# A change to a kernel

A Trainium2 kernel in raw Bass. Each change is traced through the code before it is run; then its result is given, and at the end why.

## The inputs

From the reference program:

~~~python
D_MODEL = 1024
BATCH = 1
SEQ = 128
DEPTH = 2
DEC_BATCH = 1
DEC_SEQ = 256
PAST_LEN = 128
GRID_W = 64
EPS = 1e-6
SSD_HEADS = 16
SSD_HEAD_DIM = 64
D_INNER = SSD_HEADS * SSD_HEAD_DIM
SSD_GROUPS = 2
HEADS_PER_GROUP = SSD_HEADS // SSD_GROUPS
SSD_STATE = 128
SSD_CONV = 3
SSD_CHUNK = 128
CONV_CH = D_INNER + 2 * SSD_GROUPS * SSD_STATE
MLA_HEADS = 16
Q_LORA = 384
KV_LORA = 256
QK_NOPE = 64
ROPE_DIM = 32
V_DIM = 64
ROPE_THETA = 10000.0
Q_BLOCK = 128
ATTN_SCALE = (QK_NOPE + ROPE_DIM) ** -0.5
FFT_GROUPS = 4
FFT_GROUP_W = 256
FFT_W = FFT_GROUPS * FFT_GROUP_W
D_FF = 2816
FFN_CONV = 3
N_BRANCH = 3
OFF_XBC = D_INNER
OFF_DT = OFF_XBC + CONV_CH
OFF_QD = OFF_DT + 2 * SSD_HEADS
OFF_KVD = OFF_QD + Q_LORA
OFF_FFT = OFF_KVD + KV_LORA + ROPE_DIM
IN_COLS = OFF_FFT + FFT_W
kernel_name = "hybrid_ssd_mla_fnet_diffusion_step"
~~~

The reference program's inputs, by name, type and shape:

~~~text
x_prompt: float32 [1, 128, 1024]
x_sample: float32 [1, 256, 1024]
cache_ckv: float32 [1, 2, 128, 256]
cache_kpe: float32 [1, 2, 128, 32]
state_ssm: float32 [1, 2, 2, 16, 64, 128]
c: float32 [1, 1024]
c_ctx: float32 [1024]
w_ada: float32 [2, 1024, 6144]
b_ada: float32 [2, 6144]
g_pre_mix: float32 [2, 1024]
g_post_mix: float32 [2, 1024]
g_pre_ffn: float32 [2, 1024]
g_post_ffn: float32 [2, 1024]
w_in: float32 [2, 1024, 4288]
w_gate: float32 [2, 1024, 3072]
b_gate: float32 [2, 3072]
w_o: float32 [2, 1024, 1024]
conv_ssd_w: float32 [2, 3, 1536]
conv_ssd_b: float32 [2, 1536]
dt_bias: float32 [2, 2, 16]
a_log: float32 [2, 2, 16]
d_skip: float32 [2, 16]
g_ssd_norm: float32 [2, 1024]
w_ssd_out: float32 [2, 1024, 1024]
g_q_norm: float32 [2, 384]
w_q_up: float32 [2, 384, 1536]
g_kv_norm: float32 [2, 256]
w_kv_up: float32 [2, 256, 2048]
w_mla_out: float32 [2, 1024, 1024]
w_fft_out: float32 [2, 1024, 1024]
w_up: float32 [2, 1024, 5632]
conv_ffn_w: float32 [2, 3, 5632]
conv_ffn_b: float32 [2, 5632]
w_down: float32 [2, 2816, 1024]
~~~

## The kernel

This version passes the check below. Parts that the changes do not touch are left out, as marked.

~~~python
from contextlib import ExitStack
import numpy as np
import concourse.bass as bass
from concourse import mybir
F32 = mybir.dt.float32
F32R = mybir.dt.float32r
BF16 = mybir.dt.bfloat16
ALU = mybir.AluOpType
ACT = mybir.ActivationFunctionType
AX = mybir.AxisListType
P = 128
LAYERS = 2
CTX, LAT, PAST = 128, 256, 128
T = CTX + LAT
# ... lines 15 to 17 left out
HEADS = 16
HALF = HEADS // 2
HD = 64
STATE = 128
ROPE = 32
# ... lines 23 to 32 left out
CHUNKS = T // P
PROB = 3 * LAT + CTX
RING = 4
AHEAD = 2
STAGES = {}
TILES = 0
for _name, _count in (("proj", 18), ("z", 8), ("out_ssd", 16), ("heads0", 8), ("heads1", 8),
                      ("out_mla", 16), ("f", 8), ("out_fft", 16), ("w_o", 8),
                      ("up0", 22), ("down0", 11), ("up1", 22), ("down1", 11)):
    STAGES[_name] = (TILES, _count)
    TILES += _count
# ... lines 44 to 52 left out
for _name, _count in (("b_ada", 48), ("g_pre_mix", 8), ("g_post_mix", 8), ("g_pre_ffn", 8), ("g_post_ffn", 8),
                      ("b_gate", 24), ("conv_w", 36), ("conv_b", 12), ("ffn_w", 132), ("ffn_b", 44),
                      ("d_skip", 8), ("g_ssd", 8), ("g_q", 3), ("g_kv", 2), ("dt_bias", 32), ("a_log", 32)):
    PARAMS[_name] = (N_PARAMS, _count)
# ... lines 57 to 63 stand in the diff
N_KEPT = CONSTS["dft_ch"][0]
N_DFT = N_CONSTS - N_KEPT
class Signal:
    def __init__(self, sem, per_layer):
        self.sem, self.per_layer = sem, per_layer
    def at(self, layer, n):
# ... lines 70 to 76 stand in the diff
    with ctx:
        def sb(name, shape, dt=F32):
            return ctx.enter_context(nc.sbuf_tensor(name, shape, dt))
        def sem(name):
            return ctx.enter_context(nc.semaphore(name))
        def signal(name, per_layer):
            return Signal(sem(name), per_layer)
        consts = sb("consts", [P, N_KEPT])
        params = sb("params", [P, N_PARAMS])
        raw = sb("raw", [P, RING, 1024])
        w_hi = sb("w_hi", [P, AHEAD, 1024], F32R)
        w_lo = sb("w_lo", [P, AHEAD, 1024], F32R)
        x = sb("x", [P, DB, T])
        cond_pad = sb("cond_pad", [P, DB, 32])
        mod = sb("mod", [P, DB, 2])
        cond = mod
        coef = sb("coef", [P, 6, DB, 2])
        h_hi = sb("h_hi", [P, DB, T], F32R)
        h_lo = sb("h_lo", [P, DB, T], F32R)
        in_hi = sb("in_hi", [P, DB * T + KVB * KEYS + QB * T], F32R)
        in_lo = sb("in_lo", [P, DB * T + KVB * KEYS + QB * T], F32R)
        y_hi, y_lo = (v[:, 0:FF_H * T].rearrange("p (k n) -> p k n", k=FF_H) for v in (in_hi, in_lo))
        kvq_hi, kvq_lo = (v[:, DB * T:] for v in (in_hi, in_lo))
        wide = sb("wide", [P, DB, T])
        mix = sb("mix", [P, DB, T])
        rstd = sb("rstd", [P, T])
        conv = sb("conv", [P, AHEAD, T])
        gate = sb("gate", [P, T])
        root = gate
        gated = sb("gated", [P, T])
        kpe = sb("kpe", [96, KEYS])
        ckv = sb("ckv", [P, KVB, KEYS])
        stat = sb("stat", [P, 8])
        region = sb("region", [P, 12 * 1024])
        def view(at, shape):
            n = int(np.prod(shape))
            v = region[:, at:at + n]
# ... lines 114 to 127 left out
        b_tok = view(4608, [CHUNKS, 256])
        cb = view(5376, [CHUNKS * 2, P])
        kpe_raw = region[:, 6144:6144 + CTX]
        xdt = view(6912, [2, D])
        decay = view(8960, [2 * HALF, P])
# ... lines 133 to 135 left out
        xs_tok = mix[:, :, :].rearrange(tok_major).rearrange("p (c n) -> p c n", c=CHUNKS)
        wide_tok = wide[:, :, :].rearrange(tok_major).rearrange("p (c n) -> p c n", c=CHUNKS)
        ctx_states = wide_tok
        scaled = wide_tok[:, 2, :]
        q_t = view(0, [HALF, T])
        k_t = view(3072, [HALF, KEYS])
        v_tok = view(7168, [4, HALF, HD])
        prob_t = view(9216, [3, PROB])
        prob = [wide[:, :, :].rearrange(tok_major)[:, i * PROB:(i + 1) * PROB] for i in range(2)]
        rot = conv
# ... lines 146 to 153 stand in the diff
        def mod_rows(g):
            if g == 4:
                return region[:, 12032:12032 + 2 * P]
            return dts[:, :, :].rearrange("p a b -> p (a b)")[:, g % 2 * 2 * P:(g % 2 + 1) * 2 * P]
        top, bias, total, share = ([dts[:, 8, 12 * i + 3 * j:12 * i + 3 * j + 3] for i in range(2)] for j in range(4))
# ... lines 159 to 164 stand in the diff
            return consts[:, at:at + n] if at < N_KEPT else dft[:, at - N_KEPT:at - N_KEPT + n]
        def param(name, i=0, n=1):
            at = PARAMS[name][0]
            return params[:, at + i:at + i + n]
        ident = const("ident")
        ones = const("ones")
        tri = [const("tri")[:, 0:P], const("tri")[:, P:2 * P]]
        dft_ch = const("dft_ch").rearrange("p (k n) -> p k n", k=2)
        dft_lat = const("dft_lat").rearrange("p (k s n) -> p k s n", k=2, s=2)
        dft_ctx = const("dft_ctx").rearrange("p (s n) -> p s n", s=2)
        cos, sin = const("cos"), const("sin")
        pick = const("pick")
# ... lines 177 to 186 left out
        taken = signal("taken", TILES)
# ... lines 188 to 225 left out
        transposed = signal("transposed", CHUNKS)
        tok_ready = signal("tok_ready", CHUNKS)
        dt_turned = signal("dt_turned", 1)
# ... lines 229 to 234 stand in the diff
        decay_ready = signal("decay_ready", 4 * CHUNKS)
        weighted = signal("weighted", 4 * CHUNKS)
        y_diag = signal("y_diag", 4 * CHUNKS)
        y_added = signal("y_added", 2 * CHUNKS)
# ... lines 239 to 256 left out
        scored = signal("scored", HEADS)
        maxed = signal("maxed", HEADS)
        bias_made = signal("bias_made", HEADS)
        exped = signal("exped", HEADS)
        share_made = signal("share_made", HEADS)
        evened = signal("evened", HEADS)
        p_turned = signal("p_turned", HEADS)
        p_out = signal("p_out", HEADS)
        o_made = signal("o_made", HEADS // 2)
# ... lines 266 to 272 left out
        ch_made = signal("ch_made", CHUNKS * GROUPS)
        ch_taken = signal("ch_taken", CHUNKS * GROUPS)
# ... lines 275 to 284 left out
        dve_chain = signal("dve_chain", DVE_LINKS)
# ... lines 286 to 313 left out
        def spread(ap, n):
            return ap.unsqueeze(2).broadcast_to([ap.shape[0], ap.shape[1], n])
        def repeat(ap, n):
            return ap.unsqueeze(1).broadcast_to([ap.shape[0], n, ap.shape[1]])
        def dt_turn(pe, L):
            pe.wait_ge(misc_copied.sem, misc_copied.at(L, 1))
            settle(pe, pe_marks)
            for c in range(CHUNKS):
                m = pe.transpose(ps[:, 6, c * 32:(c + 1) * 32], dt_t[:, c * P:(c + 1) * P], ident[0:32, 0:32])
            m.then_inc(dt_turned.sem, 1)
        def cumulate(pe, L):
            pe.wait_ge(dt_ready.sem, dt_ready.at(L, 1))
            dta = dts[:, 1, :].rearrange("p (c d h) -> p c d h", c=CHUNKS, d=2)
# ... lines 327 to 332 stand in the diff
            def turn_tokens(n):
                c, at = TOKEN_ORDER[n]
                at *= 512
                cols = slice(c * P, (c + 1) * P)
                for b in range(10):
                    m = pe.transpose(flat[:, at + b * P:at + (b + 1) * P], xbc[:, b, cols], ident)
                m.then_inc(transposed.sem, 1)
            late_tile(0)
            pe.wait_ge(silu_done.sem, silu_done.at(L, 10))
# ... lines 342 to 347 stand in the diff
            pe.wait_ge(dt_exp.sem, dt_exp.at(L, 2))
            late_tile(2)
            pe.wait_ge(tok_ready.sem, tok_ready.at(L, 1))
            turn_tokens(2)
            late_tile(3)
            def state(n):
                d, c = STATES[n]
                pe.wait_ge(ends_ready.sem, ends_ready.at(L, n + 1))
                pe.wait_ge(tok_ready.sem, tok_ready.at(L, 2 if n == 0 else CHUNKS))
# ... lines 357 to 373 left out
            def chunk_products():
                pe.wait_ge(tok_ready.sem, tok_ready.at(L, CHUNKS))
                pe.wait_ge(silu_done.sem, silu_done.at(L, XBC_B))
                for c in range(CHUNKS):
# ... lines 378 to 389 left out
            pe.wait_ge(taken.sem, taken.at(L, STAGES["proj"][0] + 18 + AHEAD))
            for n in range(1, 4):
                entering(n)
            def rows(u):
                c, g, d = UNITS[u]
                if u >= 2:
                    pe.wait_ge(decay_ready.sem, decay_ready.at(L, u - 1))
                for h in range(HALF):
# ... lines 398 to 408 stand in the diff
            pe.wait_ge(off_ready.sem, off_ready.at(L, 4))
            for c in range(2):
                for b in range(DB):
# ... lines 412 to 420 stand in the diff
                    pe.wait_ge(y_added.sem, y_added.at(L, u // 2 - 3))
                pe.wait_ge(xdt_ready.sem, xdt_ready.at(L, u + 1))
                pe.wait_ge(weighted.sem, weighted.at(L, u + 1))
                for h in range(HALF):
                    half = h % 2 * HD
                    m = pe.matmul(ps[half:half + HD, (u // 2) % 4, h // 2 * P:(h // 2 + 1) * P],
                                  xdt[:, d, (g * HALF + h) * HD:(g * HALF + h + 1) * HD], decay[:, u % 2 * HALF + h, :],
                                  start=(d == 0 and h < 2), stop=(d == 1), skip_group_check=True)
                m.then_inc(y_diag.sem, 1)
        def head_bank(half, t):
            return 2 * ((t - STAGES[f"heads{half}"][0]) % 4)
        def head_tile(pe, L, half, i, product, weights, tile_in):
            t = STAGES[f"heads{half}"][0] + i
# ... lines 434 to 437 left out
            if half and i == 2:
                pe.wait_ge(p_out.sem, p_out.at(L, HALF))
            if half and i == 3:
                pe.wait_ge(y_lo_made.sem, y_lo_made.at(L, DB + HALF // 2))
# ... lines 442 to 445 left out
            elif i < 6:
# ... lines 447 to 449 left out
            else:
                for s in range(KEYS // P):
                    cols = slice(s * P, (s + 1) * P)
                    parts = []
                    for kk in range(KVB):
                        wh, wl = weights(t, 0, n=256, at=kk * 256)
                        parts.append((ckv_hi[:, kk, cols], ckv_lo[:, kk, cols], wh, wl))
                    m = product(ps[:, b + s // 2, (s % 2) * 256:(s % 2 + 1) * 256], parts)
            m.then_inc(used.sem, 1)
        def attention(pe, L, half, tile, done, fill):
            t0 = STAGES[f"heads{half}"][0]
# ... lines 461 to 463 left out
            pe.wait_ge(taken.sem, taken.at(L, t0 + 6 + AHEAD))
# ... lines 465 to 506 left out
            for h in range(HALF):
                if h + 2 < HALF:
                    scores(h + 2)
                if h == 0:
                    pe.wait_ge(taken.sem, taken.at(L, t0 + 8 + AHEAD))
                    pe.wait_ge(v_ready.sem, v_ready.at(L, 2 * half + 2))
                if h == HALF - 2:
                    pe.wait_ge(exped.sem, exped.at(L, base + HALF - 1))
# ... lines 515 to 521 left out
        def fourier(pe, L):
# ... lines 523 to 532 left out
            pe.wait_ge(ch_taken.sem, ch_taken.at(L, CHUNKS * GROUPS))
# ... lines 534 to 552 left out
        UNITS = [(c, g, d) for c in range(CHUNKS) for g in range(2) for d in range(2)]
# ... lines 554 to 593 left out
        def ssd_gates(L, act, refill):
            def body(t, turn, j, k, i, is_gate, buf):
# ... lines 596 to 600 left out
                if is_gate:
                    act.wait_ge(used.sem, used.at(L, t + 1))
                    act.wait_ge(taken.sem, taken.at(L, t + AHEAD))
# ... lines 604 to 606 left out
        def ssd_merge(L, low_weight, link):
            dve = nc.vector
            def body(t, turn, j, k, i, is_gate, buf):
                if is_gate:
                    low_weight(L, t, turn, j)
                    dve.wait_ge(gate_made.sem, gate_made.at(L, i + 1))
                    after(dve).then_inc(taken.sem, 1)
# ... lines 614 to 623 left out
                dve.tensor_tensor(mix[:, i, :], buf, ps[:, 2 * (j % 2), 0:T], ALU.mult).then_inc(taken.sem, 1)
# ... lines 625 to 627 left out
        def gates(L, act, refill, stage, branch):
            def body(t, turn, j, k, i, is_gate):
                refill(L, t, turn, j)
                if is_gate:
                    act.wait_ge(taken.sem, taken.at(L, t + AHEAD))
# ... lines 633 to 674 left out
        def ssd_act(L, act, refill):
# ... lines 676 to 691 left out
            act.activation(dts[:, 7, :], acum_ps[:, 96:192], ACT.Exp).then_inc(dt_exp.sem, 1)
# ... lines 693 to 714 left out
        def attention_act(L, act, refill, half):
            t0 = STAGES[f"heads{half}"][0]
# ... lines 717 to 765 left out
            o_hi(L, base // 2 + HALF // 2 - 1)
# ... lines 767 to 769 left out
        def y_los(L, n, value):
            dve = nc.vector
            for k in range(DB):
                dve.wait_ge(y_hi_made.sem, y_hi_made.at(L, n * DB + k + 1))
                dve.tensor_tensor(y_lo[:, k, :], value(k), y_hi[:, k, :].bitcast(F32), ALU.subtract)\
                   .then_inc(y_lo_made.sem, 1)
        def merge(L, stage, branch):
            dve = nc.vector
            def low_weight(t, j):
                dve.wait_ge(hi_made.sem, hi_made.at(L, t + AHEAD + 1))
                dve.tensor_tensor(w_lo[:, j % AHEAD, :], raw[:, (j + AHEAD) % RING, :],
                                  w_hi[:, j % AHEAD, :].bitcast(F32), ALU.subtract).then_inc(lo_made.sem, 1)
            def body(t, turn, j, k, i, is_gate):
                if is_gate:
                    low_weight(t, j)
                    dve.wait_ge(gate_made.sem, gate_made.at(L, i + branch * DB + 1))
                    after(dve).then_inc(taken.sem, 1)
                    return
                dve.wait_ge(used.sem, used.at(L, t + 1))
                bank = ps[:, 2 * (j % 2), 0:T]
                dve.wait_ge(mixed.sem, mixed.at(L, i + (1 + (branch - 1) * DB)))
                dve.tensor_tensor(gated[:, :], gate[:, :], bank, ALU.mult).then_inc(taken.sem, 1)
                dve.wait_ge(taken.sem, taken.at(L, t + 1 + AHEAD))
# ... lines 793 to 795 left out
        def per_chunk(ap):
            return ap.rearrange("p (c n) -> p c n", c=CHUNKS)
        def dt_magnitude(L, dve, link):
            dt, mag = dts[:, 0, :], dts[:, 2, :]
            dve.wait_ge(dt_in.sem, dt_in.at(L, 1))
            link(L, dve.tensor_tensor(per_chunk(dt), per_chunk(dt), repeat(param("dt_bias", 0, 32), CHUNKS), ALU.add))
            link(L, dve.tensor_scalar(mag, dt, -1.0, None, ALU.mult))
            dve.tensor_tensor(mag, mag, dt, ALU.max).then_inc(dt_abs.sem, 1)
        def step_sizes(L, dve, link, part):
            dt, dta, _, e, ea_log, s2 = (dts[:, i, :] for i in range(6))
            poly = dts[:, 8, :]
            if part == 0:
                dve.wait_ge(dt_exp.sem, dt_exp.at(L, 1))
                link(L, dve.tensor_scalar(s2, e, 2.0, None, ALU.add))
# ... lines 810 to 817 stand in the diff
            link(L, dve.scalar_tensor_tensor(out=poly, in0=poly, scalar=1.0, in1=e, op0=ALU.add, op1=ALU.mult))
            link(L, dve.tensor_scalar(dt, dt, 0.0, None, ALU.max))
            link(L, dve.scalar_tensor_tensor(out=dt, in0=poly, scalar=2.0, in1=dt, op0=ALU.mult, op1=ALU.add))
# ... lines 821 to 831 stand in the diff
            for d in range(2):
                m = dve.tensor_copy(acum.rearrange("p (c d h) -> p c d h", c=CHUNKS, d=2)[:, :, d, :],
                                    acum_ps[:, d * 48:(d + 1) * 48].rearrange("p (c h) -> p c h", c=CHUNKS))
# ... lines 835 to 840 stand in the diff
            exp_end, exp_all, poly = (dts[:, i, :] for i in (6, 7, 8))
            dve.wait_ge(dt_exp.sem, dt_exp.at(L, 2))
            def heads(v):
# ... lines 844 to 846 left out
            link(L, dve.tensor_tensor(poly, dt, exp_end, ALU.mult))
            for n, (d, c) in enumerate(STATES):
                if n == 0:
                    dve.wait_ge(tok_ready.sem, tok_ready.at(L, 2))
                if n == 2:
# ... lines 852 to 855 left out
                    dve.wait_ge(tok_ready.sem, tok_ready.at(L, CHUNKS))
# ... lines 857 to 860 left out
                dve.tensor_tensor(heads(x_end[:, n % 2, :]), heads(xs_tok[:, c, :]), at_heads(poly, d, c), ALU.mult)\
# ... lines 862 to 865 left out
            for n, (d, c) in enumerate(ENTERING):
                off = flat[:, 2048 + 1024 * (n % 2):3072 + 1024 * (n % 2)]
                dve.wait_ge(off_made.sem, off_made.at(L, n + 1))
                if n < 2:
                    dve.tensor_tensor(heads(off_tok[:, c - 1, :]), heads(off), at_heads(exp_a, d, c), ALU.mult)\
                       .then_inc(off_ready.sem, 1)
                    link(L, dve.tensor_tensor(heads(h_state[:, d, :]), heads(h_state[:, d, :]), at_heads(exp_all, d, c),
# ... lines 873 to 875 left out
                else:
                    link(L, dve.tensor_tensor(heads(scaled), heads(off), at_heads(exp_a, d, c), ALU.mult))
# ... lines 878 to 909 left out
            for u, (c, g, d) in enumerate(UNITS):
                dve.wait_ge(decay_ready.sem, decay_ready.at(L, u + 1))
                buf = decay[:, u % 2 * HALF:(u % 2 + 1) * HALF, :]
                dve.tensor_tensor(buf, buf, repeat(cb[:, 2 * c + g, :], HALF), ALU.mult).then_inc(weighted.sem, 1)
# ... lines 914 to 922 left out
            dve.wait_ge(y_added.sem, y_added.at(L, 2 * CHUNKS))
        def attention_dve(L, dve, link, split, tick_taken, half):
            t0 = STAGES[f"heads{half}"][0]
            def take(half, i):
# ... lines 927 to 934 left out
                elif i in (1, 3):
# ... lines 936 to 938 left out
                    dve.tensor_tensor(rot[:, 0, :], ps[:, b, 0:T], cos, ALU.mult).then_inc(q_rot.sem, 1)
                    dve.tensor_tensor(rot[:, 1, :], ps[:, b + 1, 0:T], sin, ALU.mult).then_inc(q_rot.sem, 1)
# ... lines 941 to 1008 left out
        def _(pool):
# ... lines 1010 to 1012 left out
            def side_load(L, g):
# ... lines 1014 to 1017 left out
                elif g == 5:
                    pool.wait_ge(y_added.sem, y_added.at(L, 2 * CHUNKS))
# ... lines 1020 to 1042 left out
            for L in range(LAYERS):
# ... lines 1044 to 1064 left out
                pool.tensor_copy(k_t[64:96, :, :], repeat(kpe[64:96, :], HALF)).then_inc(kpe_spread.sem, 1)
                pool.wait_ge(o_made.sem, o_made.at(L, HEADS // 2))
# ... lines 1067 to 1079 left out
        def _(pe):
# ... lines 1081 to 1090 left out
            def tile_in(L, t, ago=2):
                pe.wait_ge(lo_made.sem, lo_made.at(L, t + 1))
                pe.wait_ge(taken.sem, taken.at(L, t + 3 - ago))
            def tile_product(t, j, hi, lo, parts=None, banks=2):
                for kk in range(DB):
                    if parts:
                        pe.wait_ge(parts[0].sem, parts[1] + kk)
# ... lines 1098 to 1108 left out
            def added_sum(L, which):
                pe.wait_ge(added.sem, added.at(L, (which + 1) * (DB - 1)))
                pe.matmul(ps[:, 7, 0:T], ones, mix[:, 0, :], start=True, stop=True).then_inc(sums.sem, 1)
# ... lines 1112 to 1121 left out
            def out_project(L, stage, branch):
                def body(t, turn, j, k):
# ... lines 1124 to 1126 left out
                    first = isinstance(k, int) and k == 1
# ... lines 1128 to 1131 left out
            def side(L, g):
                queue = side_in[SIDE_QUEUE[g]]
                pe.wait_ge(queue.sem, queue.at(L, SIDE_ARRIVED[g]))
                for kk in range(DB // 2):
                    for i in range(SIDE_TILES):
                        if g == 3:
                            tile = side_spare[0][:, i * 1024:(i + 1) * 1024] if i < 3 else side_spare[1]
                        elif g in (4, 5):
# ... lines 1140 to 1145 left out
            def columns(L, g):
# ... lines 1147 to 1150 left out
                for p in range(2):
                    m = pe.matmul(mod_cols[v % 2][:, 8 * (g % 2) + 4 * p:8 * (g % 2) + 4 * p + 4],
                                  mod_rows(g)[:, p * P:(p + 1) * P], pick, start=True, stop=True)
# ... lines 1154 to 1157 left out
            with pe.Fori(0, LAYERS) as L:
# ... lines 1159 to 1167 left out
                t0 = STAGES["proj"][0]
                tile_in(L, t0)
                tile_product(t0, 0, h_hi, h_lo, (h_lo_made, h_lo_made.at(L, 1)), 4)
# ... lines 1171 to 1178 stand in the diff
                    tile_product(t, j, h_hi, h_lo, None, 4)
                lagged(pe, t0 + 1, XBC_B, conv_tile)
                def late_tile(i):
                    t = t0 + 1 + XBC_B + i
# ... lines 1183 to 1188 left out
                pe.wait_ge(y_added.sem, y_added.at(L, 2 * CHUNKS - 1))
                def z_tile(t, turn, j, k):
                    if k == 2:
                        norm_sum(L, 2, latent_squares)
                        norm_sum(L, 3, latent_squares[:, KVB:, :], bank=5)
# ... lines 1194 to 1198 left out
                def ssd_out(t, turn, j, k, i, is_gate, buf):
                    if isinstance(k, int) and k == 1:
                        added_sum(L, 0)
                    tile_in(L, t)
                    first = isinstance(k, int) and k == 2
# ... lines 1204 to 1232 left out
                for half in range(2):
# ... lines 1234 to 1243 left out
                    t0 = STAGES[f"down{half}"][0]
                    own = 5 + half
                    fresh = [b for b in (7, 4, 5, 6) if b != own]
                    ups = [t % 4 for t in range(t0 - 4, t0)]
                    for k in range(FF_H):
# ... lines 1249 to 1259 stand in the diff
                            if k == FF_H - 1 and n < DB - 1:
                                m.then_inc(down_made.sem, 1)
                        m.then_inc(used.sem, 1)
                    m = pe.matmul(ps[0:1, 6, 510:511], ones[:, 0:1], ones[:, 0:1], start=True, stop=True)
                    m.then_inc(down_made.sem, 1)
                pe.wait_ge(down_taken.sem, down_taken.at(L, DB // 2 + DOWN_LAST[1].index(4) + 1))
                columns(L, 11)
                for n in range(DB):
                    pe.wait_ge(squares.sem, squares_at(L, 7, n + 1))
                    pe.matmul(ps[:, 7, 0:T], ones, last_squares[n % 4], start=(n == 0), stop=(n == DB - 1))\
                      .then_inc(last_summed.sem, 1)
        @block.scalar
        def _(act):
            def refill(L, t, turn, j):
                act.wait_ge(used.sem, used.at(L, t + 1))
                nxt = (j + AHEAD) % RING
                act.wait_ge(arrived[nxt].sem, arrived[nxt].at(L, 16 * (turn + (j + AHEAD) // RING + 1)))
                act.activation(w_hi[:, j % AHEAD, :], raw[:, nxt, :], ACT.Copy).then_inc(hi_made.sem, 1)
            def rows(L, g):
                act.wait_ge(side_used.sem, side_used.at(L, g + 3))
                if g > 1:
                    act.wait_ge(cols_made.sem, cols_made.at(L, g - 1))
                act.activation(mod_rows(g), ps[:, 5 + g % 2, 0:2 * P], ACT.Copy).then_inc(rows_out.sem, 1)
# ... lines 1283 to 1315 left out
            with act.Fori(0, LAYERS) as L:
# ... lines 1317 to 1333 left out
                def proj(t, turn, j, k):
                    if isinstance(k, int) and k == 3:
                        act.wait_ge(dt_abs.sem, dt_abs.at(L, 1))
                        act.activation(dts[:, 3, :], dts[:, 2, :], ACT.Exp, scale=-1.0)
                        act.activation(dts[:, 4, 0:32], param("a_log", 0, 32), ACT.Exp).then_inc(dt_exp.sem, 1)
# ... lines 1339 to 1344 left out
                    if isinstance(k, int) and k == 1:
                        act.wait_ge(dt_turned.sem, dt_turned.at(L, 1))
                        act.activation(dts[:, 0, :], ps[:, 6, 0:96], ACT.Copy).then_inc(dt_in.sem, 1)
                t0 = STAGES["proj"][0]
                refill(L, t0, t0 // RING, t0 % RING)
                bank = ps[:, tile_bank(t0, 4), :]
                act.activation(dt_t[:, :], bank[0:32, 0:T], ACT.Copy)
                act.activation(kpe_raw[64:96, :], bank[64:96, 0:CTX], ACT.Copy).then_inc(misc_copied.sem, 1)
# ... lines 1353 to 1356 left out
                def z_tile(t, turn, j, k):
# ... lines 1358 to 1362 left out
                    if k == 0:
                        act.wait_ge(taken.sem, taken.at(L, STAGES["proj"][0] + 18 + AHEAD))
# ... lines 1365 to 1445 left out
                for half in range(2):
# ... lines 1447 to 1467 left out
                    t0 = STAGES[f"down{half}"][0]
# ... lines 1469 to 1486 left out
        def _(dve):
            steps = [0]
            def link(L, ins):
                steps[0] += 1
                ins.then_inc(dve_chain.sem, 1)
                dve.wait_ge(dve_chain.sem, dve_chain.at(L, steps[0]))
            def split(L, t, turn, j):
                dve.wait_ge(hi_made.sem, hi_made.at(L, t + AHEAD + 1))
                dve.tensor_tensor(w_lo[:, j % AHEAD, :], raw[:, (j + AHEAD) % RING, :],
                                  w_hi[:, j % AHEAD, :].bitcast(F32), ALU.subtract).then_inc(lo_made.sem, 1)
            def lo_part(out, value, hi):
                return dve.tensor_tensor(out, value, hi.bitcast(F32), ALU.subtract)
            def tick_taken():
                after(dve).then_inc(taken.sem, 1)
# ... lines 1501 to 1521 left out
            def vector(L, v):
# ... lines 1523 to 1534 left out
                elif kind == 2:
# ... lines 1536 to 1542 left out
            def residual(L, which, signal_):
                times_rstd(L, 0, wide)
                for k in range(DB):
# ... lines 1546 to 1548 left out
                    for s, (lo, hi) in enumerate(SEGS):
# ... lines 1550 to 1553 left out
            def taps(L, n, j, w_name, k, last):
                dve.wait_ge(conv_mid.sem, conv_mid.at(L, n + 1))
                bank, buf = ps[:, tile_bank(j, 4), :], conv[:, j % 2, :]
                for lo, hi in SEGS:
                    m = dve.scalar_tensor_tensor(out=buf[:, lo + 1:hi], in0=bank[:, lo:hi - 1],
# ... lines 1559 to 1562 left out
                for lo, hi in SEGS:
                    m = dve.scalar_tensor_tensor(out=buf[:, lo:hi - 1], in0=bank[:, lo + 1:hi],
# ... lines 1565 to 1569 left out
            for _ in range(2):
                after(dve).then_inc(side_used.sem, 1)
            after(dve).then_inc(caches_free.sem, 1)
            dve.wait_ge(loaded, 48)
# ... lines 1574 to 1582 stand in the diff
                   .then_inc(lo_made.sem, 1)
            for _ in range(AHEAD):
                tick_taken()
            for _ in range(DB):
                after(dve).then_inc(x_ready.sem, 1)
            with dve.Fori(0, LAYERS) as L:
# ... lines 1589 to 1596 left out
                t0 = STAGES["proj"][0]
                dve.wait_ge(misc_copied.sem, misc_copied.at(L, 1))
                bank = ps[:, tile_bank(t0, 4), :]
                dve.tensor_tensor(gated[64:96, :], bank[32:64, 0:T], sin[32:64, :], ALU.mult).then_inc(kpe_ready.sem, 1)
                dve.tensor_tensor(kpe[64:96, 0:T], bank[64:96, 0:T], cos[64:96, :], ALU.mult).then_inc(kpe_ready.sem, 1)
                dve.wait_ge(kpe_ready.sem, kpe_ready.at(L, 2))
                tick_taken()
                split(L, t0, t0 // RING, t0 % RING)
                dve.tensor_tensor(kpe[64:96, 0:T], kpe[64:96, 0:T], gated[64:96, :], ALU.add).then_inc(kpe_ready.sem, 1)
                def conv_tile(t, turn, j, k):
                    split(L, t, turn, j)
                    taps(L, k, j, "conv_w", k, None)
# ... lines 1609 to 1620 stand in the diff
                    into = ckv[:, i, 0:T] if i < KVB else q_raw[i - KVB]
                    dve.wait_ge(used.sem, used.at(L, t + 1))
                    dve.tensor_copy(into, ps[:, LATE_BANKS[i], 0:T]).then_inc(taken.sem, 1)
# ... lines 1624 to 1627 left out
                def y_lo_part(k):
                    dve.wait_ge(y_hi_made.sem, y_hi_made.at(L, k + 1))
                    dve.scalar_tensor_tensor(out=y_lo[:, k, :], in0=wide[:, k, :], scalar=param("g_ssd", k),
                                             in1=y_hi[:, k, :].bitcast(F32), op0=ALU.mult, op1=ALU.subtract)\
                       .then_inc(y_lo_made.sem, 1)
                def z_tile(t, turn, j, k):
# ... lines 1634 to 1643 left out
                    elif k == 3:
# ... lines 1645 to 1650 left out
                    elif k == 4:
                        dve.wait_ge(roots.sem, roots.at(L, 3))
                        link(L, dve.reciprocal(rstd[:, :], gated[:, :]))
                    elif k == 5:
# ... lines 1655 to 1657 left out
                    elif k == 6:
# ... lines 1659 to 1675 left out
                def sums_of_halves(g):
# ... lines 1677 to 1679 left out
                    dve.tensor_tensor(wide[:, 2 * g + 1, :], u, v, ALU.subtract).then_inc(uv_taken.sem, 1)
# ... lines 1681 to 1708 left out
                for half in range(2):
# ... lines 1710 to 1726 left out
                    t0 = STAGES[f"down{half}"][0]
                    for k in range(FF_H):
                        if k < FF_H - 1:
                            split(L, t0 + k, (t0 + k) // RING, (t0 + k) % RING)
                        tick_taken()
                    if half == 0:
                        for n in range(0, DB, 2):
                            b = DOWN_LAST[0][n]
                            dve.wait_ge(down_made.sem, down_made.at(L, n + 1))
                            dve.tensor_copy(wide[:, b, :], ps[:, b, 0:T]).then_inc(down_taken.sem, 1)
                    else:
                        dve.wait_ge(down_taken.sem, down_taken.at(L, DB // 2))
                        dve.wait_ge(down_taken_act.sem, down_taken_act.at(L, DB // 2))
                        for n, b in enumerate(DOWN_LAST[1]):
# ... lines 1741 to 1746 left out
                    t = t0 + FF_H - 1
# ... lines 1748 to 1751 left out
            assert steps[0] == DVE_LINKS, steps
def dft(n, scale):
    i = np.arange(n)
    angle = 2 * np.pi * ((i[:, None] * i[None, :]) % n) / n
    return np.cos(angle) * scale, np.sin(angle) * scale
def rope_swap():
    q = ROPE // 4
    i = np.arange(ROPE)
    second = (i // q) % 2 == 1
    return np.where(second, i - q, i + q), np.where(second, 1.0, -1.0)
def constant_tables():
    out = np.zeros((P, N_CONSTS), np.float32)
    def put(name, value):
        at, n = CONSTS[name]
        out[:, at:at + n] = np.asarray(value, np.float64).reshape(P, n)
    i = np.arange(P)
# ... lines 1768 to 1773 stand in the diff
    c, s = dft(LAT, LAT ** -0.5)
    put("dft_lat", np.stack([c, -s], 1).reshape(2, P, 2, LAT).transpose(1, 0, 2, 3))
    c, s = dft(CTX, CTX ** -0.5)
    put("dft_ctx", np.stack([c, -s], 1))
    quarter = ROPE // 4
    inv = (10000.0 ** (-np.arange(quarter, dtype=np.float32) / quarter)).astype(np.float32)
    t = np.arange(LAT)
    pos = np.stack([t // 64, t % 64]).astype(np.float32)
    f = np.arange(ROPE)
    angle = (pos[f // (2 * quarter)] * inv[f % quarter][:, None]).astype(np.float32).astype(np.float64)
    _, sign = rope_swap()
    cos = np.concatenate([np.ones((ROPE, CTX)), np.cos(angle)], 1)
    sin = np.concatenate([np.zeros((ROPE, CTX)), np.sin(angle) * sign[:, None]], 1)
    put("cos", np.tile(cos, (4, 1)))
    put("sin", np.tile(sin, (4, 1)))
    return out
def pack_weights(w):
    tiles = np.zeros((LAYERS * TILES, P, 1024), np.float32)
    swap, _ = rope_swap()
    n = np.arange(P)
    mirror = (GROUP_W * np.arange(GROUPS)[:, None] + np.concatenate([n, [P], GROUP_W - n[1:]])[None, :]).reshape(-1)
    o_xbc, o_dt, o_q, o_kv, o_f = 1024, 1024 + 1536, 1024 + 1536 + 32, 1024 + 1536 + 32 + QL, \
        1024 + 1536 + 32 + QL + KVL + ROPE
    for layer in range(LAYERS):
        w_in, w_gate, w_up = w["w_in"][layer], w["w_gate"][layer], w["w_up"][layer]
        def put(stage, k, m):
            tile = tiles[layer * TILES + STAGES[stage][0] + k]
            m = m.transpose(1, 0, 2).reshape(P, -1)
            tile[:, :m.shape[1]] = m
        def cols(matrix, at, n=P):
            return matrix[:, at:at + n].reshape(-1, P, n)
        for k in range(XBC_B):
            put("proj", 1 + k, cols(w_in, o_xbc + k * P))
        pe = w_in[:, o_kv + KVL:o_kv + KVL + ROPE]
        put("proj", 0, np.concatenate([w_in[:, o_dt:o_dt + 32], pe[:, swap], pe, pe], 1).reshape(-1, P, P))
        for k in range(KVB):
            put("proj", XBC_B + 1 + k, cols(w_in, o_kv + k * P))
        for k in range(QB):
            put("proj", XBC_B + 1 + KVB + k, cols(w_in, o_q + k * P))
        for k in range(DB):
            put("z", k, cols(w_in, k * P))
            put("f", k, cols(w_in, o_f + k * P))
            put("w_o", k, cols(w["w_o"][layer], k * P))
# ... lines 1817 to 1823 left out
        for half in range(2):
# ... lines 1825 to 1845 left out
def pack_params(w):
    out = np.zeros((LAYERS, P, N_PARAMS), np.float32)
    def put(name, value):
        at, n = PARAMS[name]
        out[:, :, at:at + n] = value.transpose(1, 0, 2)
# ... lines 1851 to 1901 left out
~~~

## The check

Each version is built for the chip and then run in the instruction-level simulator with its race detector on. The run must end, and the outputs must be finite and agree with the reference within bounds. A version can fail by a data race, a semaphore race, a deadlock, NaN or inf, wrong values, a read of memory that it has not written, or a refusal by the build. The simulator fills memory that was never written with NaN and refuses most reads of bytes that still belong to an earlier tile.

## Change 1, to the kernel above

~~~diff
--- before.py
+++ after.py
@@ -57,7 +57,7 @@
     N_PARAMS += _count
 CONSTS = {}
 N_CONSTS = 0
-for _name, _count in (("ident", 128), ("tri", 256), ("ones", 128), ("cos", T), ("sin", T), ("pick", 4), ("dft_ch", 2 * 257),
+for _name, _count in (("ident", 128), ("tri", 256), ("ones", 128), ("cos", T), ("sin", T), ("pick", 4), ("heads", 32), ("dft_ch", 2 * 257),
                       ("dft_lat", 2 * 2 * 256), ("dft_ctx", 2 * 128)):
     CONSTS[_name] = (N_CONSTS, _count)
     N_CONSTS += _count
@@ -70,7 +70,7 @@
         return layer * self.per_layer + n
 NORM_BLOCKS = (DB, KVB, QB, DB, DB, DB, DB)
 DOWN_LAST = ((3, 0, 1, 2, 4, 5, 7, 6), (7, 4, 0, 1, 2, 3, 5, 6))
-DVE_LINKS = 41
+DVE_LINKS = 40
 def build_program(nc, a_x, a_cond, a_state, a_ckv, a_kpe, a_params, a_consts, a_weights, a_ada,
                   o_x, o_ckv, o_kpe, o_state):
     ctx = ExitStack()
@@ -146,8 +146,8 @@
         f_ch = view(0, [CHUNKS, GROUPS, 257])
         dft = view(12288 - N_DFT, [N_DFT])
         dts = sb("dts", [P, 9, CHUNKS * 32])
-        dta_parts = sb("dta_parts", [P, 3, CHUNKS * 32], BF16)
-        tri_bf = sb("tri_bf", [P, 2, P], BF16)
+        acum_parts = sb("acum_parts", [P, CHUNKS * 2, 4, 16], BF16)
+        heads_bf = sb("heads_bf", [P, 32], BF16)
         far_bf = sb("far_bf", [P, 2, P], BF16)
         ident_bf = sb("ident_bf", [P, P], BF16)
         dt_t = gated[0:32, :]
@@ -159,6 +159,7 @@
         ps = ctx.enter_context(nc.psum_tensor("ps", [P, 8, 512], F32))
         flat = ps[:, :, :].rearrange("p b n -> p (b n)")
         acum_ps = ps[:, 6, 96:96 + 192]
+        acum_rows = region[:, 6656:6656 + T // 2].bitcast(BF16)
         mod_cols = [ps[:, 4, T + 16 * i:T + 16 * (i + 1)] for i in range(2)]
         def const(name):
             at, n = CONSTS[name]
@@ -229,6 +230,9 @@
         dt_in = signal("dt_in", 1)
         dt_ready = signal("dt_ready", 1)
         acum_sums = signal("acum_sums", 1)
+        acum_split = signal("acum_split", 1)
+        acum_turned = signal("acum_turned", 1)
+        acum_rows_in = signal("acum_rows_in", 1)
         cb_made = signal("cb_made", 1)
         xdt_ready = signal("xdt_ready", 4 * CHUNKS)
         rows_made = signal("rows_made", 4 * CHUNKS)
@@ -327,6 +331,14 @@
             for d in range(2):
                 pe.matmul(acum_ps[:, d * 48:(d + 1) * 48], tri[d], dta[:, :, d, :], start=True, stop=True)
             pe.matmul(acum_ps[:, 96:192], ones, dts[:, 1, :], start=True, stop=True).then_inc(acum_sums.sem, 1)
+        def turn_acum(pe, L):
+            pe.wait_ge(acum_split.sem, acum_split.at(L, 1))
+            for c in range(CHUNKS):
+                for d in range(2):
+                    parts = acum_parts[:, 2 * c + d, :, :].rearrange("p i h -> p (i h)")
+                    m = pe.matmul(ps[64 * d:64 * d + 64, 7, c * P:(c + 1) * P], parts, ident_bf[:, :],
+                                  start=True, stop=True)
+            m.then_inc(acum_turned.sem, 1)
         TOKEN_ORDER = [(2, 3), (0, 0), (1, 3)]
         LATE_BANKS = (1, 7, 6, 7, 6)
         def ssd(pe, L, late_tile):
@@ -342,6 +354,7 @@
             pe.wait_ge(rows_out.sem, rows_out.at(L, 5))
             pe.wait_ge(taken.sem, taken.at(L, STAGES["proj"][0] + 12 + AHEAD))
             turn_tokens(0)
+            pe.wait_ge(acum_rows_in.sem, acum_rows_in.at(L, 1))
             late_tile(1)
             pe.wait_ge(taken.sem, taken.at(L, STAGES["proj"][0] + 14 + AHEAD))
             turn_tokens(1)
@@ -398,11 +411,9 @@
                     bank = ps[:, 4 + 2 * (u % 2) + h // 4, :]
                     if h % 4 == 0:
                         pe.matmul(bank, ident_bf[:, :], repeat(far_bf[:, d, :], 4), start=True, stop=False)
-                    at = c * 32 + d * 16 + g * HALF + h
-                    for i in range(3):
-                        m = pe.matmul(bank[:, h % 4 * P:(h % 4 + 1) * P],
-                                      dta_parts[:, i, at:at + 1].broadcast_to([P, P]), tri_bf[:, d, :],
-                                      start=False, stop=(h % 4 == 3 and i == 2))
+                    at = d * HEADS + g * HALF + h
+                    m = pe.matmul(bank[:, h % 4 * P:(h % 4 + 1) * P], heads_bf[:, at:at + 1].broadcast_to([P, P]),
+                                  acum_rows[:, c * P:(c + 1) * P], start=False, stop=(h % 4 == 3))
                 m.then_inc(rows_made.sem, 1)
             pe.wait_ge(off_ready.sem, off_ready.at(L, 3))
             rows(0)
@@ -412,9 +423,10 @@
                     m = pe.transpose(ps[:, 2 * c + b // 4, b % 4 * P:(b % 4 + 1) * P], off_tok[:, c, b * P:(b + 1) * P],
                                      ident)
                 m.then_inc(off_turned.sem, 1)
+            rows(1)
             for u, (c, g, d) in enumerate(UNITS):
-                if u + 1 < len(UNITS):
-                    rows(u + 1)
+                if u + 2 < len(UNITS):
+                    rows(u + 2)
                 if u == 0:
                     pe.wait_ge(off_back.sem, off_back.at(L, 2))
                 if d == 0 and u >= 8:
@@ -810,8 +822,11 @@
                 link(L, dve.reciprocal(s2, s2))
                 link(L, dve.tensor_tensor(e, e, s2, ALU.mult))
                 link(L, dve.tensor_tensor(s2, e, e, ALU.mult))
-                link(L, dve.tensor_scalar(poly, s2, 1.0 / 17, None, ALU.mult))
-                for q in (15, 13, 11, 9, 7, 5, 3):
+                return
+            if part < 3:
+                if part == 1:
+                    link(L, dve.tensor_scalar(poly, s2, 1.0 / 17, None, ALU.mult))
+                for q in ((15, 13, 11), (9, 7, 5, 3))[part - 1]:
                     link(L, dve.scalar_tensor_tensor(out=poly, in0=poly, scalar=1.0 / q, in1=s2, op0=ALU.add,
                                                      op1=ALU.mult))
                 return
@@ -821,11 +836,6 @@
             dve.scalar_tensor_tensor(out=per_chunk(dta), in0=per_chunk(dt), scalar=-1.0,
                                      in1=repeat(ea_log[:, 0:32], CHUNKS), op0=ALU.mult, op1=ALU.mult)\
                .then_inc(dt_ready.sem, 1)
-            dve.wait_ge(dt_ready.sem, dt_ready.at(L, 1))
-            link(L, dve.tensor_copy(dta_parts[:, 0, :], dta))
-            link(L, dve.tensor_tensor(s2, dta, dta_parts[:, 0, :], ALU.subtract))
-            link(L, dve.tensor_copy(dta_parts[:, 1, :], s2))
-            link(L, dve.tensor_tensor(dta_parts[:, 2, :], s2, dta_parts[:, 1, :], ALU.subtract))
         def cumulated(L, dve, link):
             acum, minus_acum, end = dts[:, 2, :], dts[:, 3, :], dts[:, 5, :]
             dve.wait_ge(acum_sums.sem, acum_sums.at(L, 1))
@@ -835,6 +845,16 @@
             link(L, m)
             dve.tensor_scalar(minus_acum, acum, -1.0, None, ALU.mult)
             dve.tensor_tensor(end, acum_ps[:, 96:192], acum, ALU.subtract).then_inc(to_end.sem, 1)
+        def split_acum(L, dve, link):
+            acum = dts[:, 2, :]
+            whole, rest = (v.rearrange("p (c h) -> p c h", h=16) for v in (acum, dts[:, 8, :]))
+            link(L, dve.tensor_copy(acum_parts[:, :, 0, :], whole))
+            link(L, dve.tensor_tensor(rest, whole, acum_parts[:, :, 0, :], ALU.subtract))
+            link(L, dve.tensor_copy(acum_parts[:, :, 1, :], rest))
+            dve.tensor_tensor(acum_parts[:, :, 2, :], rest, acum_parts[:, :, 1, :], ALU.subtract).then_inc(acum_split.sem, 1)
+        def take_acum_rows(L, dve):
+            dve.wait_ge(acum_turned.sem, acum_turned.at(L, 1))
+            dve.tensor_copy(acum_rows[:, :], ps[:, 7, 0:T]).then_inc(acum_rows_in.sem, 1)
         def ssd_dve(L, dve, link, late_take):
             dt = dts[:, 0, :]
             acum, minus_acum, exp_a, end = (dts[:, i, :] for i in (2, 3, 4, 5))
@@ -1171,8 +1191,10 @@
                 def conv_tile(t, turn, j, k):
                     if isinstance(k, int) and k == 1:
                         dt_turn(pe, L)
-                    if isinstance(k, int) and k == 6:
+                    if isinstance(k, int) and k == 8:
                         cumulate(pe, L)
+                    if isinstance(k, int) and k == 11:
+                        turn_acum(pe, L)
                     if isinstance(k, int) and k == XBC_B - 1:
                         side(L, 4)
                     tile_in(L, t, 2 if isinstance(k, int) and k < 3 else 4)
@@ -1249,11 +1271,11 @@
                         t = t0 + k
                         pe.wait_ge(lo_made.sem, lo_made.at(L, t + 1))
                         pe.wait_ge(y_lo_made.sem, y_lo_made.at(L, 4 * DB + half * FF_H + 1 + k))
-                        for n, b in enumerate(DOWN_LAST[half] if k else fresh + [own] + ups):
+                        for n, b in enumerate(DOWN_LAST[half] if k else fresh + ups + [own]):
                             if k == 0 and b == own:
                                 pe.wait_ge(rows_out.sem, rows_out.at(L, 11 + half))
-                            if k == 0 and n >= 4:
-                                pe.wait_ge(taken.sem, taken.at(L, t0 - 4 + (n - 4) + 1 + AHEAD))
+                            if k == 0 and b in ups:
+                                pe.wait_ge(taken.sem, taken.at(L, t0 - 4 + ups.index(b) + 1 + AHEAD))
                             wh, wl = weights(t % RING, b)
                             m = product(ps[:, b, 0:T], [(wh, wl, y_hi[:, k, :], y_lo[:, k, :])],
                                         first=(k == 0), last=(k == FF_H - 1))
@@ -1574,9 +1596,10 @@
             dve.memset(cond_pad[:, :, 2:32], 0.0).then_inc(cond_ready, 1)
             dve.memset(stat[:, 7:8], EPS).then_inc(ready, 1)
             for d in range(2):
-                dve.tensor_copy(tri_bf[:, d, :], tri[d])
                 dve.tensor_scalar(far_bf[:, d, :], tri[d], 1.0, 1e30, ALU.subtract, ALU.mult)
             dve.tensor_copy(ident_bf[:, :], ident)
+            dve.tensor_copy(heads_bf[:, :], const("heads"))
+            dve.memset(acum_parts[:, :, 3, :], 0.0)
             for t in range(AHEAD):
                 dve.wait_ge(hi_made.sem, t + 1)
                 dve.tensor_tensor(w_lo[:, t, :], raw[:, t, :], w_hi[:, t, :].bitcast(F32), ALU.subtract)\
@@ -1609,12 +1632,14 @@
                     if isinstance(k, int):
                         if k == 2:
                             dt_magnitude(L, dve, link)
-                        elif k == 3:
-                            step_sizes(L, dve, link, 0)
-                        elif k == 4:
-                            step_sizes(L, dve, link, 1)
-                        elif k == 6:
+                        elif 3 <= k < 7:
+                            step_sizes(L, dve, link, k - 3)
+                        elif k == 8:
                             cumulated(L, dve, link)
+                        elif k == 9:
+                            split_acum(L, dve, link)
+                        elif k == 11:
+                            take_acum_rows(L, dve)
                 lagged(dve, t0 + 1, XBC_B, conv_tile)
                 def late_take(i):
                     t = t0 + 1 + XBC_B + i
@@ -1768,6 +1793,8 @@
     put("ident", np.eye(P))
     put("tri", np.concatenate([i[:, None] <= i[None, :], i[:, None] >= i[None, :]], 1))
     put("ones", np.ones((P, P)))
+    put("heads", (i[:, None] % 64 < 48) & (i[:, None] // 64 == np.arange(32)[None, :] // 16)
+        & (i[:, None] % 16 == np.arange(32)[None, :] % 16))
     put("pick", (i[:, None] // 64 == np.arange(4)[None, :] // 2) & (i[:, None] % 32 == np.arange(4)[None, :] % 2))
     c, s = dft(GROUP_W, GROUP_W ** -0.5)
     put("dft_ch", np.concatenate([c[:, P:P + 1], c[:, 0:P], s[:, 0:P]], 1).reshape(2, P, 257).transpose(1, 0, 2))
~~~

### Trace

1. Hunks in order:
- CONSTS gains `heads` (32 columns) before `dft_ch`; DVE_LINKS goes 41 to 40.
- `dta_parts` and `tri_bf` go; `acum_parts` [P,6,4,16] bf16 and `heads_bf` [P,32] bf16 come.
- `acum_rows` is a bf16 view of region 6656..6848. Three signals are added.
- `turn_acum` writes PSUM bank 7; the PE waits on `acum_rows_in` before `late_tile(1)`.
- `rows(u)` does one matmul per head instead of three; `rows` runs two units ahead.
- `step_sizes` is cut into four parts; dta splitting becomes `split_acum` and `take_acum_rows`.
- PE hooks move to k=8 and k=11. The first down tile visits `own` last.
- Set-up writes `heads_bf` and zeroes part 3. DVE hooks are k=3..6, 8, 9, 11. The host fills `heads`.

2. Constants. N_KEPT was 128+256+128+384+384+4 = 1284 and is now 1316. It comes from `CONSTS["dft_ch"][0]`, so `heads` lies inside `consts` and N_DFT stays 1794. SBUF per partition: +128 (consts), +768-576, +64-512, a net of -128 bytes. Space shrinks.

3. Link count. Four `link` calls leave the end of `step_sizes`; `split_acum` brings three. The poly start keeps one link and the lists (15,13,11) and (9,7,5,3) keep seven. 41-4+3 = 40, so `assert steps[0] == DVE_LINKS` holds if all hooks fire. Could k=5, 8 or 9 arrive as a non-integer? `lagged` is left out. Integers 6 and XBC_B-1 = 11 were already needed on the PE, and the old DVE used 6; the printed lines do not settle 8 and 9 directly.

4. Step-size parts. k=3 runs part 0 and returns after s2. k=4 runs part 1 (poly start, three terms), k=5 part 2 (`[...][1]`, four terms). k=6 is part 3, which skips `if part < 3` and computes dt and dta with `dt_ready`. Every value crossing a part is linked. The Horner order is unchanged.

5. Is there a cycle among PE and DVE? The PE before tile 8 waits for `dt_ready`, made at DVE tile 6, which needs PE tile 6 and weights only. The DVE at 8 waits for `acum_sums`, already issued before PE tile 8. The PE before tile 11 waits for `acum_split` from DVE tile 9. The DVE at 11 waits for `acum_turned`, issued before PE tile 11. Each distance is at least as loose as the old pair (PE 6 on DVE 4), and `tile_in` with ago=4 asks only for older takes. No cycle.

6. Split arithmetic. `whole` views dts row 2 as 6 groups of 16, group 2c+d, matching the `(c d h)` copy in `cumulated`, whose last copy is linked. Part 0 is bf16(acum), rest is the difference in dts row 8, part 1 is bf16(rest), part 2 the remainder. Each read of a fresh value follows a link. Row 8 held poly, whose last reader is linked. The later write of poly in `ssd_dve` comes after the DVE waited for `acum_turned`, which implies `acum_split`. So its last reader has finished.

7. Turning. For d=0 the output is partitions 0..63, for d=1 64..127, M=64, K=128, both operands bf16 in SBUF. Output row i*16+h at column t is parts[t,i,h]. Six outputs of 128 columns fill 384 fp32, inside one 512-column bank. Each has start and stop set; nothing accumulates, so a `first_mm` that clears bits over the whole bank in its quadrants, as the Trainium skill's PSUM page states, costs no data. Rows 48..63 and 112..127 come from the zeroed part 3, so no NaN reaches the later product with a zero weight.

8. Who else uses bank 7? `late_tile(1)` does (LATE_BANKS[1]=7), and it now follows `pe.wait_ge(acum_rows_in.sem, ...)`, incremented by the DVE copy that reads the bank. `late_tile(0)` goes to bank 1, `turn_tokens(0)` starts at flat column 1536 and ends at 2816, banks 3 to 5. Convolution tiles use the four-bank rotation; `side(L, 4)` goes to bank 5. The norm sum in bank 7 precedes the h values these tiles multiply. No collision in the printed lines.

9. Is region 6656..6848 free? `cb` ends at 6144, `kpe_raw` at 6272, and `xdt` starts at 6912. `k_t` (3072..7168) covers it, but attention comes after `y_added` reaches 2*CHUNKS, hence after every `rows` read. Side group 5 also waits for that. Lines 114 to 127 and 133 to 135, and group 4's tiles, are left out; an overlap there cannot be read off.

10. `rows`. Column d*16+g*8+h of `heads` is one where k%64<48, k//64==d and k%16==g*8+h: the three parts of one head. The product is acum[t] for that head on every output row, which is what dta against tri gave. `far_bf` opens the bank with start, four 128-column pieces add, and stop falls at h%4==3. The 0/1 weights are exact in bf16, and the copied rows were bf16 values already.

11. Two units ahead. rows(0) and rows(1) use banks 4,5 and 6,7. In unit 0, rows(2) waits for `decay_ready` 1, meaning unit 0's banks were read. In unit 5, rows(7) waits for 6. The last, rows(11) in unit 9, waits for 10. Could this starve ACT? Decay for unit u needs decay slot u%2 free, i.e. y_diag of u-2, already issued; unit u's product waits for `weighted` u+1 anyway. In unit 0 the wait now precedes `off_back`, but the transposes were issued before it. rows(1) sits where it did, after those transposes.

12. Down order. For down0, own=5, fresh=[7,4,6], ups are the four banks 0..3; for down1, own=6, fresh=[7,4,5]. All eight banks appear once. Each `ups` bank waits for `t0 - 4 + ups.index(b) + 1 + AHEAD`, the same values as the old n-4. `rows_out` still guards own. The ups' takes do not depend on own, so the delay creates no new dependency.

13. Set-up and reuse. `heads_bf` and the memset precede the first `lo_made`, which the PE needs; `dve.wait_ge(loaded, 48)` precedes them. The next layer's rewrite of `acum_parts` comes after the DVE's own `acum_turned` wait. `tri_bf` and `dta_parts` have no remaining reader in the printed code. The removed `dt_ready` wait guarded only the removed readers; the PE keeps its own.

14. Weighing. No printed line yields a fault. The riskiest new access is the bank 7 and `acum_rows` pair, closed by the `acum_rows_in` wait before `late_tile(1)`. What remains is an unseen neighbour of region 6656 and the unseen `lagged`. The forecast is a pass.

Verdict before the run: it passes the check (chance of passing: 84 in 100).

### Result

The version passed the check. It also gave the right result on a Trainium2 chip.

## Why change 1 passed

A near version failed with a data race:

~~~text
PsumBankConflict: PSUM bank conflict (core 0): PE WRITE(ps) and the earlier DVE READ(ps) both use PSUM bank 7, partitions 0-31, and nothing orders them: the earlier instruction is DVE instruction #152 and engine PE is only synchronized with DVE instructions through #150.
Prior Instruction I-7834 : DVE TensorCopy wait:S[acum_turned]>=R[DVE_tmp_7528] out=[dt.bfloat16@region_set+13312:[[24576, 128], [1, 384]]] in=[dt.float32@ps_set+3584:[[4096, 128], [1, 384]]]  update:S[acum_rows_in]++1
[cut]
~~~

From that version to this one:

~~~diff
--- before.py
+++ after.py
@@ -355,4 +355,5 @@
             pe.wait_ge(taken.sem, taken.at(L, STAGES["proj"][0] + 12 + AHEAD))
             turn_tokens(0)
+            pe.wait_ge(acum_rows_in.sem, acum_rows_in.at(L, 1))
             late_tile(1)
             pe.wait_ge(taken.sem, taken.at(L, STAGES["proj"][0] + 14 + AHEAD))
@@ -416,5 +417,4 @@
                 m.then_inc(rows_made.sem, 1)
             pe.wait_ge(off_ready.sem, off_ready.at(L, 3))
-            pe.wait_ge(acum_rows_in.sem, acum_rows_in.at(L, 1))
             rows(0)
             pe.wait_ge(off_ready.sem, off_ready.at(L, 4))
~~~

The easiest place to break is PSUM bank 7. `turn_acum` fills it, the DVE's `take_acum_rows` copies `ps[:, 7, 0:T]` out, and `LATE_BANKS[1]` sends `late_tile(1)` to the same bank. In this version `pe.wait_ge(acum_rows_in.sem, acum_rows_in.at(L, 1))` stands just before `late_tile(1)`, and that semaphore is incremented by the copy itself.

The near version had the wait only before `rows(0)`, which protects the readers of `acum_rows` but comes after the late tiles. Its message names the reader: the DVE TensorCopy updating `acum_rows_in`, instruction #152, with the PE synchronized only through #150. The PE write is unnamed; it is likely that of `late_tile(1)`. The wait before `turn_tokens(0)` asks for `12 + AHEAD`, which counts proj tiles 0 to 11, while the copy belongs to `k == 11`, tile 12. The wait for `14 + AHEAD` comes after `late_tile(1)`.

The deciding rule is in the PSUM page of the Trainium skill: two engines must not access one bank and quadrant at once, and the chip does not arbitrate. It warns of a collision error and wrong data. The near version was not run on a chip in what is printed. The one moved wait also covers `rows(0)`, later on the same PE queue.

The trace in hindsight. Step 8 decided it, finding both users of bank 7 and the wait between them. Step 5 is false in two phrases. "needs PE tile 6 and weights only": the chain also waits on the ScalarE, through `dt_exp` in part 0 and `hi_made` in `split`. "asks only for older takes": `tile_in` also waits for `lo_made` at t + 1, the DVE's split at tile t - 2. Neither closes a cycle. The doubts of step 3 (`lagged` passing integers 8 and 9) and step 9 (left-out views and group 4 tiles near region 6656 to 6848) rested on unseen lines; the passing run settles them for the simulator, and the right result on the chip agrees. Step 8's remark on the earlier norm sum in bank 7 also leaned on unseen lines.

To carry over. When a change borrows a PSUM bank for a short product, find the next PE write to that bank and check that a wait before it covers the evacuating copy; a wait placed at the first use of the copied data can come too late.
